# A change to a kernel

A Trainium2 kernel in raw Bass. Each change is traced through the code before it is run; then its result is given, and at the end why.

## The inputs

From the reference program:

~~~python
D_MODEL = 1024
BATCH = 1
SEQ = 256
DEPTH = 2
GRID_W = 64
CTX_LEN = 256
N_HEADS_A = 4
DH_A = 64
DV_A = 2 * DH_A
WIDTH_A = N_HEADS_A * DV_A
N_HEADS_B = 4
DK_B = 64
DV_B = 64
WIDTH_BK = N_HEADS_B * DK_B
WIDTH_B = N_HEADS_B * DV_B
FN_GROUPS = 4
FN_GROUP_DIM = 64
WIDTH_C = FN_GROUPS * FN_GROUP_DIM
MIX_WIDTH = WIDTH_A + WIDTH_B + WIDTH_C
PROJ_SIZES = (WIDTH_A, WIDTH_A, WIDTH_A, WIDTH_BK, WIDTH_BK, WIDTH_BK, WIDTH_B, WIDTH_B, WIDTH_C)
PROJ_WIDTH = 3 * WIDTH_A + 3 * WIDTH_BK + 2 * WIDTH_B + WIDTH_C
D_FF = 2816
CONV_W = 3
Q_BLOCK = 128
CHUNK = 64
ROPE_BASE = 10000.0
EPS = 1e-6
N_MIXERS = 2
CONV_EXPAND = 2
CONV_WIDTH = D_MODEL * CONV_EXPAND
CONV_K = 3
HEAD_DIM = 64
HEADS_PER_GROUP = D_MODEL // HEAD_DIM
DILATED_GROUPS = ((128, 1), (512, 4), (2048, 16))
N_GROUPS = len(DILATED_GROUPS)
ATTN_WIDTH = HEADS_PER_GROUP * HEAD_DIM
QKV_COLS = N_GROUPS * 3 * ATTN_WIDTH
BLOCK = 128
N_BUCKETS = 32
MAX_DISTANCE = 2048
N_CONV_LAYERS = (DEPTH + 1) // 2
def setup_inputs(seed=0):
    out = dict(first_inputs(seed))
    for name, value in second_inputs(seed + 1).items():
        if name != "x":
            out[name + "_2"] = value
    return out
def setup_inputs(seed=0):
    import zlib
    import numpy as np
    out = dict(_drawn_inputs(seed))
    spreads = {}
    factors = {'lam_qk': 4.407,
     'subln_w': 3.04,
     'hgrn_norm_w': 6.316,
     'conv_b': 4.745,
     'attn_norm_2': 2.802,
     'attn_q_gain_2': 6.793,
     'attn_k_gain_2': 6.529}
    for name, (base, spread) in spreads.items():
        noise = np.random.default_rng([zlib.crc32(name.encode()), seed]).standard_normal(out[name].shape)
        drawn = base * np.exp(spread * noise) if base else spread * noise
        out[name] = __import__('jax').numpy.asarray(drawn.astype(out[name].dtype))
    for name, factor in factors.items():
        out[name] = (out[name] * factor).astype(out[name].dtype)
    return out
~~~

## The kernel

This version passes the check below. Parts that the changes do not touch are left out, as marked.

~~~python
import math
from contextlib import ExitStack
import numpy as np
import concourse.bass as bass
from concourse import mybir
F32 = mybir.dt.float32
F32R = mybir.dt.float32r
U8 = mybir.dt.uint8
ALU = mybir.AluOpType
ACT = mybir.ActivationFunctionType
AX = mybir.AxisListType
P = 128
DM = 1024
KT = DM // P
SEQ = 256
NT = 4
# ... lines 17 to 19 left out
DFF = 2816
FT = DFF // P
CEXP = 2048
ET = CEXP // P
NG = 3
# ... lines 25 to 34 stand in the diff
def scan_matrices():
# ... lines 36 to 103 left out
class Signal:
    def __init__(self, sem, keys):
        self.sem = sem
        self.count = {k: i + 1 for i, k in enumerate(keys)}
    def after(self, key):
        return self.count[key]
# ... lines 110 to 115 left out
def program(nc, A, wide_c, mask_c, hot_c, tab_c, out):
# ... lines 117 to 121 left out
    with ctx:
# ... lines 123 to 129 left out
        ht_r = at_top("mixer_scratch", KT * 512, F32, SLOTS * SLOT)
        ht_b = at_top("mixer_scratch_2", KT * 512, F32, SLOTS * SLOT + KT * 512)
        ring_hi = sb("weights_high", HIGH * SLOT, F32R)
        res = sb("residual", NT * DM)
        arena = sb("arena", 12288)
        mg = sb("merge_and_gates", 6144)
# ... lines 136 to 163 left out
        HF = arena[:, 0:FT * 512].rearrange("p (f n) -> p f n", f=FT)
# ... lines 165 to 207 left out
        SE = ht_r[:, 2048:2568].rearrange("p (b n) -> p b n", b=2)
        KD = ht_r[:, 2568:3080].rearrange("p (b n) -> p b n", b=2)
        rope_t = scr[:, 1536:2048].rearrange("p (b n) -> p b n", b=2)
# ... lines 211 to 219 stand in the diff
        n_t = scr[:, 1024:2048].rearrange("p (b n) -> p b n", b=2)
# ... lines 221 to 232 left out
        slot_in = [sem(f"slot_in{i}") for i in range(SLOTS)]
        slot_part = sem("slot_read_part_way")
        read_at, parts_read = [], [0]
        full = sem("psum_full")
# ... lines 237 to 249 left out
        def S(name, keys):
            return Signal(sem(name), keys)
# ... lines 252 to 268 left out
        def units(li):
            out_ = []
# ... lines 271 to 276 stand in the diff
        z_ready = S("z_ready", [u for u in UN if is_full(*u)])
# ... lines 278 to 282 left out
        def att_units(li):
            return [(t, h) for t in (range(NT) if li == 0 else range(2, NT)) for h in range(NH_A)]
# ... lines 285 to 290 left out
        FK = [(li, f) for li in range(DEPTH) for f in range(FT)]
        f_mid = S("ff_centre", [(li, 2 * f2 + j, a) for li in range(DEPTH) for f2 in range(FT // 2) for a in range(2) for j in range(2)])
        f_exp = S("ff_silu", FK)
        f_out = S("ff_product", FK)
# ... lines 295 to 301 left out
        BU = [(h, t) for h in range(NH) for t in range(2)]
# ... lines 303 to 307 left out
        def column(rows_ap, n, halves=False):
            c0 = ncol[0]
            ncol[0] += n
            done = 0
# ... lines 312 to 320 left out
        for li in range(DEPTH):
# ... lines 322 to 343 left out
        def pcol(key, j=0):
# ... lines 345 to 354 left out
        FILL = {"start": [(0, n) for n in range(8)],
                ("w_in", 0): [(0, n) for n in range(8, 20)],
                ("w_up", 0): [(0, n) for n in range(20, 24)] + [(1, n) for n in range(8)],
                ("w_in", 1): [(1, n) for n in range(8, 20)],
# ... lines 359 to 364 stand in the diff
            return FILL[stage][n - 1:n] if n else []
        def plan_ada(li, n):
            by_columns(("ada", li, n), A["w_ada"][li, :, :], 256 * n)
        W_IN = [("qa", 0, 0), ("qa", 1, 256), ("ka", 0, 512), ("ka", 1, 768), ("va", 0, 1024), ("va", 1, 1024),
                ("ihgh", 0, 2304), ("ihgh", 1, 2304), ("qh", 0, 1536), ("uf", 0, 2816), ("zz", 0, 1792), ("zz", 1, 1792)]
        DOWN = [(4 * i, min(4, FT - 4 * i)) for i in range((FT + 3) // 4)]
        for n in range(8):
            plan_ada(0, n)
        for li in range(DEPTH):
# ... lines 374 to 392 left out
        C_IN = (1, 2, 3, 0)
# ... lines 394 to 418 left out
        for li in range(DEPTH):
# ... lines 420 to 430 left out
        def bank(key, n=512):
# ... lines 432 to 436 left out
        def taken_after(key):
            return taken_of(key), group[key] // BANKS + 1
# ... lines 439 to 444 stand in the diff
# ... lines 445 to 447 left out
        def _(pe):
# ... lines 449 to 480 left out
            def norm(N):
                first = True
                for k in range(KT):
                    o = open_group((N, k))
                    for t in norm_tiles(N):
                        if first:
                            pe.wait_ge(scaled.sem, scaled.after((N, t)))
# ... lines 488 to 490 left out
            def wait_normed(N):
                pe.wait_ge(ht_done.sem, ht_done.after((N, KT - 1)))
            def ada(li, n):
                wh, wl = halves(weights(("ada", li, n)), KT)
                o = open_group(("ada", li, n))
                for k in range(KT):
                    pe.matmul(o[0:4, 0:256], cond[:, k, :], wh[:, k, :], start=(k == 0), stop=False)
                    last = pe.matmul(o[0:4, 0:256], cond[:, k, :], wl[:, k, :], start=False, stop=(k == KT - 1))
                last.then_inc(full, 1)
                release()
            def ada_spread(li, n):
                pe.wait_ge(*taken_after(("ada", li, n)))
# ... lines 503 to 535 left out
            def w_in(li):
                live = range(NT) if li == 0 else range(2, NT)
                xcols = slice(0, 512) if li == 0 else slice(256, 512)
                wait_normed(("n1", li))
                n = 0
                def after():
                    for lj in fill(("w_in", li), n):
                        ada(*lj)
                    for lj in spread(("w_in", li), n):
                        ada_spread(*lj)
# ... lines 546 to 583 left out
            def fourier(li):
                streams = (0, 1) if li == 0 else (1,)
                pe.wait_ge(s_wf, 16 * (li + 1))
                for s in streams:
# ... lines 588 to 601 left out
                    pe.wait_ge(*taken_after(("f2", li, s)))
# ... lines 603 to 608 left out
            def hgrn(li):
# ... lines 610 to 632 left out
                def apply(i):
                    d, t = un[i]
                    b = i % 2
                    if is_full(li, i):
# ... lines 637 to 641 left out
                        for lp in range(4):
                            for par in range(2):
                                o = open_group(("S", li, i, lp, par))
                                r = slice(64 * par, 64 * par + 64)
                                for lv in range(2):
                                    level = 2 * lp + lv
                                    for p in range(2):
# ... lines 649 to 651 left out
                                        else:
# ... lines 653 to 660 stand in the diff
                                pe.wait_ge(*taken_after(("SU", li, i - 2)))
                            for p in range(2):
                                h = 2 * p + par
                                last = pe.matmul(o[:, p * 64:(p + 1) * 64], ACC[:, d, par, p, :], IH[:, t, h * 64:(h + 1) * 64],
# ... lines 665 to 679 left out
# ... lines 680 to 686 stand in the diff
# ... lines 687 to 689 left out
            def attention(li):
                au = att_units(li)
# ... lines 692 to 694 left out
                for t in range(NT):
                    pe.wait_ge(*taken_after(("va", li, t)))
                U = len(au)
                for st in range(U + 3):
# ... lines 699 to 713 left out
                    if 0 <= st - 2 < U:
# ... lines 715 to 719 left out
                        for j in range(nj):
                            last = pe.matmul(o[:, 0:P], AT[:, u % 2, j * P:(j + 1) * P], VA[:, j, h * P:(h + 1) * P],
                                             start=(j == 0), stop=(j == nj - 1))
                        last.then_inc(full, 1)
                    if 0 <= st - 3 < U:
                        u = st - 3
# ... lines 726 to 731 stand in the diff
                    pe.wait_ge(*taken_after(("oT", li, u)))
                for p in range(2):
                    pe.wait_ge(*taken_after(("rec", li, p)))
# ... lines 735 to 767 left out
            def ffn(li):
                xcols = slice(0, 512) if li == 0 else slice(256, 512)
                live = range(NT) if li == 0 else range(2, NT)
                norm(("n2", li))
                wait_normed(("n2", li))
# ... lines 773 to 790 left out
            for n in range(9):
                for lj in fill("start", n):
                    ada(*lj)
                for lj in spread("start", n):
                    ada_spread(*lj)
            for li in range(DEPTH):
# ... lines 797 to 804 stand in the diff
            wait_normed(("cn", 0))
            for e in range(ET // 2):
                for q in C_IN:
# ... lines 808 to 821 left out
            wait_normed(("an", 0))
# ... lines 823 to 855 left out
            U = len(BU)
# ... lines 857 to 900 left out
        def _(sp):
            sp.dma_start(wide[:, :], wide_c).then_inc(s_const, 16)
            sp.dma_start(arena[:, 0:2 * LEVELS * P], mask_c).then_inc(s_const, 16)
# ... lines 904 to 907 left out
            for n, (key, src) in enumerate(plan):
                if n >= SLOTS:
                    sp.wait_ge(*read_at[n - SLOTS])
                _, k, m = src.shape
                sp.dma_start(slot(n)[:, 0:k * m].rearrange("p (k n) -> p k n", k=k), src).then_inc(slot_in[n % SLOTS], 16)
# ... lines 913 to 919 left out
        def _(pool):
# ... lines 921 to 925 left out
            def pow_norm(N):
                for t in norm_tiles(N):
# ... lines 928 to 941 stand in the diff
# ... lines 942 to 946 left out
# ... lines 947 to 954 stand in the diff
                pool.wait_ge(res_new.sem, res_new.after(("w_down", li)))
# ... lines 956 to 977 left out
        def _(act):
# ... lines 979 to 984 left out
            def split_next():
                n = next_slot[0]
                if n == len(plan):
                    return
                next_slot[0] += 1
                used = plan[n][1].shape[1] * plan[n][1].shape[2]
                act.wait_ge(slot_in[n % SLOTS], 16 * (n // SLOTS + 1))
                if n >= HIGH:
                    act.wait_ge(*read_at[n - HIGH])
                act.activation(hi_slot(n)[:, 0:used], slot(n)[:, 0:used], ACT.Copy).then_inc(hi_in.sem, 1)
            def norm(N):
                for t in norm_tiles(N):
# ... lines 997 to 1002 left out
                    elif t == norm_tiles(N)[0]:
                        act.wait_ge(res_new.sem, res_new.after({("n2", 0): ("w_out", 0), ("n1", 1): ("w_down", 0), ("n2", 1): ("w_out", 1),
# ... lines 1005 to 1011 left out
                for k in range(KT):
                    act.wait_ge(full, full_after((N, k)))
                    if k >= 2:
                        act.wait_ge(ht_done.sem, ht_done.after((N, k - 2)))
                    x, v = bank((N, k)), n_t[:, k % 2, :]
                    if N[0] in ("n1", "n2"):
                        m = 0 if N[0] == "n1" else 2
                        if 0 in norm_tiles(N):
                            act.activation(v[:, 0:256], x[:, 0:256], ACT.Identity, scale=nscale[:, k, 1:2],
                                           bias=modt[:, N[1], m, k, 1:2]).then_inc(scalar_step, line.one())
                        act.activation(v[:, 256:512], x[:, 256:512], ACT.Identity, scale=nscale[:, k, 0:1],
# ... lines 1023 to 1028 stand in the diff
                act.activation(grow[:, ADA_NO[li, n] % 2, :], bank(key)[0:4, 0:256], ACT.Copy).then_inc(taken_of(key), 1)
            def w_in(li):
                lo = 0 if li == 0 else 256
# ... lines 1032 to 1038 left out
                for n, (name, h, _) in enumerate(W_IN):
# ... lines 1040 to 1053 left out
                    elif name == "qh":
                        for p in range(2):
                            evict(("qh", li, p), QH[:, p, lo:512], 512 - lo)
# ... lines 1057 to 1066 stand in the diff
                act.wait_ge(scalar_step, line.n)
# ... lines 1068 to 1081 left out
                        act.activation(BG[:, t, :], BG[:, t, :], ACT.Ln, bias=1.0).then_inc(b_soft.sem, 1)
# ... lines 1083 to 1088 stand in the diff
                    for f in range(2):
                        evict(("f1", li, s, f), FS[:, f, :], 512)
                    evict(("f2", li, s), YT4, 512)
# ... lines 1092 to 1095 left out
            def hgrn(li):
                def gates(i):
                    b = i % 2
                    if is_full(li, i):
                        for p in range(2):
                            for hf in range(2):
                                key = ("E", li, i, p, hf)
                                act.wait_ge(full, full_after(key))
                                if i >= 2 and is_full(li, i - 2):
                                    act.wait_ge(full, full_after(("O", li, i - 2, 1)))
                                act.activation(XE[b][:, p, 4 * hf:4 * hf + 4, :],
                                                         bank(key).rearrange("p (l n) -> p l n", l=4), ACT.Exp).then_inc(taken_of(key), 1)
                    if i < 6:
                        key = ("suf", li, i)
                        act.wait_ge(full, full_after(key))
                        if i >= 2:
                            act.wait_ge(*taken_after(("SU", li, i - 2)))
                        act.activation(SE[:, b, 0:258], bank(key, 258), ACT.Exp).then_inc(taken_of(key), 1)
                gates(0)
# ... lines 1115 to 1120 stand in the diff
                    act.wait_ge(full, full_after(("rec", li, 1)))
                    act.activation(MT[:, 4 + p, lo:512], bank(key)[:, lo:512], ACT.Copy).then_inc(taken_of(key), 1)
            def attention(li):
                au = att_units(li)
                U = len(au)
                lam_init = 0.8 - 0.6 * math.exp(-0.3 * li)
                for st in range(U + 3):
                    if st < U:
                        u = st
                        t, h = au[u]
# ... lines 1131 to 1147 left out
                    if 0 <= st - 2 < U:
# ... lines 1149 to 1155 left out
                        act.activation(ON[:, u % 2, :], bank(("av", li, u), P), ACT.Square,
                                       scale=1.0 / math.sqrt(128.0), accum_out=ossq[:, b]).then_inc(o_sq.sem, 1)
                    if 0 <= st - 3 < U:
                        u = st - 3
                        t, h = au[u]
# ... lines 1161 to 1166 stand in the diff
                    act.wait_ge(full, full_after(last_read))
                elif n >= 2:
                    act.wait_ge(*read_at[item[FS_KEYS[FS_KEYS.index(key) - 2]]])
                act.activation(HH[:, b:b + nrow, lo:lo + X.shape[2]], X[:, r0:r0 + nrow, :], ACT.Copy).then_inc(part_hi.sem, 1)
            def ffn(li):
# ... lines 1172 to 1177 stand in the diff
                            f = 2 * f2 + j
                            if f2:
                                act.wait_ge(f_out.sem, f_out.after((li, f - 2)))
                            key = ("u", li, f, a)
# ... lines 1182 to 1199 stand in the diff
                evict(("cols", c), cols[:, c * P:c * P + n], n)
            act.wait_ge(*taken_after(("cols", 0)))
# ... lines 1202 to 1209 stand in the diff
            for li in range(DEPTH):
# ... lines 1211 to 1223 stand in the diff
            norm(("cn", 0))
            for e2 in range(ET // 2):
                for q in C_IN:
                    for j in range(2):
                        e = 2 * e2 + j
# ... lines 1229 to 1231 left out
                        if q == 1:
                            if e >= 2:
                                act.wait_ge(c_out.sem, c_out.after(e - 2))
# ... lines 1235 to 1245 stand in the diff
                for key in four:
# ... lines 1247 to 1255 left out
            for g, a, j in A_IN:
# ... lines 1257 to 1275 left out
                    pend = []
# ... lines 1277 to 1283 stand in the diff
                    h, t = BU[u]
# ... lines 1285 to 1304 left out
        def _(dve):
            line = Line()
            next_slot = [0]
            def split_next():
                n = next_slot[0]
                if n == len(plan):
                    return
                next_slot[0] += 1
                used = plan[n][1].shape[1] * plan[n][1].shape[2]
                dve.wait_ge(hi_in.sem, hi_in.after(split_keys[n]))
                dve.tensor_tensor(slot(n, ring_lo)[:, 0:used], slot(n)[:, 0:used], hi_slot(n)[:, 0:used], ALU.subtract).then_inc(lo_in.sem, 1)
            def norm(N):
                m = {"n1": 0, "n2": 2}.get(N[0])
                if m is not None:
                    dve.tensor_scalar(nscale, modt[:, N[1], m + 1, :, :], 1.0, None, ALU.add).then_inc(vector_step, line.one())
# ... lines 1320 to 1323 left out
                for t in norm_tiles(N):
                    dve.wait_ge(row_scale.sem, row_scale.after((N, t)))
                    if N == ("fn", 0):
                        if t == 2:
                            dve.wait_ge(s_fw, 16)
                        done = vector_step if t == 2 else res_new.sem
                        dve.scalar_tensor_tensor(RES[:, t, :], RES[:, t, :], rstd[:, t:t + 1], GB[:, 0, :],
                                                 ALU.mult, ALU.mult).then_inc(done, line.one() if t == 2 else 1)
# ... lines 1332 to 1335 left out
                lo = 0 if 0 in norm_tiles(N) else 256
                for k in range(KT):
                    v = n_t[:, k % 2, lo:512]
                    dve.wait_ge(*taken_after((N, k)))
# ... lines 1340 to 1345 stand in the diff
                if sec in GATES:
                    if q == 0:
                        seen_gb[0] += 32 if li == 0 else 16
                        dve.wait_ge(s_gb, seen_gb[0])
                    for s in range(2 if li == 0 else 1):
                        k2 = ("gb", li, n, s)
                        dve.wait_ge(full, full_after(k2))
                        d = GB[:, s, q * 256:(q + 1) * 256]
                        dve.tensor_tensor(d, bank(k2, 256), d, ALU.add).then_inc(taken_of(k2), 1)
                else:
                    m = {0: 0, 1: 1, 3: 2, 4: 3}[sec]
                    key = ("mc", li, n)
                    dve.wait_ge(full, full_after(key))
                    c0 = col["b_ada", li] + 2 * n
                    bb = cols[:, c0:c0 + 2].unsqueeze(2).to_broadcast([P, 2, 2])
                    dve.tensor_tensor(modt[:, li, m, 2 * q:2 * q + 2, :], bank(key, 4).rearrange("p (k s) -> p k s", s=2), bb,
                                      ALU.add).then_inc(taken_of(key), 1)
                    dve.wait_ge(*taken_after(key))
            def w_in(li):
                if li:
# ... lines 1366 to 1370 left out
                    dve.wait_ge(vector_step, line.n)
# ... lines 1372 to 1378 stand in the diff
                                dve.wait_ge(full, full_after(key))
                                b = hd % 2
                                dve.tensor_tensor(rope_t[:, b, :], bank(key, 256), sinT, ALU.mult).then_inc(vector_step, line.one())
# ... lines 1382 to 1392 stand in the diff
                for t in range(NT):
# ... lines 1394 to 1396 left out
                    done = vector_step if li else g_ready.sem
                    dve.scalar_tensor_tensor(GL[:, t, :], z, 0.0, SP[:, t, :], ALU.min,
                                             ALU.subtract).then_inc(done, line.one() if li else 1)
# ... lines 1400 to 1409 left out
                if li:
                    dve.wait_ge(vector_step, line.n)
# ... lines 1412 to 1417 stand in the diff
                    d, t = un[i]
                    b = i % 2
                    if is_full(li, i):
# ... lines 1421 to 1445 left out
                def apply(i):
                    d, t = un[i]
                    b = i % 2
                    if is_full(li, i):
                        for lp in range(4):
                            dve.wait_ge(full, full_after(("S", li, i, lp, 1)))
                            for lv in range(2):
# ... lines 1453 to 1461 left out
# ... lines 1462 to 1467 stand in the diff
                            o = OREC[:, t, :].rearrange("p (q a n) -> p q a n", q=2, a=2)[:, :, par, :]
# ... lines 1469 to 1496 left out
# ... lines 1497 to 1503 stand in the diff
                for t in live:
# ... lines 1505 to 1508 left out
# ... lines 1509 to 1514 stand in the diff
# ... lines 1515 to 1517 left out
# ... lines 1518 to 1523 stand in the diff
                lam_init = 0.8 - 0.6 * math.exp(-0.3 * li)
                for st in range(U + 3):
                    if st < U:
                        u = st
                        t, h = au[u]
                        n = 256 if t < 2 else 512
                        b = u % 2
                        for c in range(2):
                            dve.wait_ge(full, full_after(("s", li, u, c)))
# ... lines 1533 to 1538 stand in the diff
                        dve.reciprocal(arec[:, b, :], asum[:, b, :]).then_inc(vector_step, line.one())
                        dve.wait_ge(vector_step, line.n)
                        dve.tensor_tensor(arec[:, b, 1:2], arec[:, b, 1:2], neglam[:, li:li + 1], ALU.mult).then_inc(vector_step, line.one())
                        dve.tensor_scalar(E2[:, b, 0, 0:n], E2[:, b, 0, 0:n], arec[:, b, 0:1], None, ALU.mult).then_inc(vector_step, line.one())
                        dve.wait_ge(vector_step, line.n)
                        dve.scalar_tensor_tensor(E2[:, b, 0, 0:n], E2[:, b, 1, 0:n], arec[:, b, 1:2],
                                                                       E2[:, b, 0, 0:n], ALU.mult, ALU.add).then_inc(a_ready.sem, 1)
                    if 0 <= st - 2 < U:
                        u = st - 2
                        b = u % 2
# ... lines 1549 to 1554 stand in the diff
                    dve.wait_ge(full, full_after(key))
                    r = RES[:, t, c * 512:(c + 1) * 512]
                    if not gated:
                        dve.tensor_tensor(r, bank(key), r, ALU.add).then_inc(taken_of(key), 1)
                        continue
# ... lines 1560 to 1568 left out
            def split_rows(X, key, n, r0, nrow, lo):
                b = 4 * (n % 2)
                dve.wait_ge(part_hi.sem, part_hi.after(key))
                c = slice(lo, lo + X.shape[2])
                dve.tensor_tensor(HL[:, b:b + nrow, c], X[:, r0:r0 + nrow, :], HH[:, b:b + nrow, c], ALU.subtract).then_inc(part_lo.sem, 1)
            def ffn(li):
                norm(("n2", li))
                lo = 0 if li == 0 else 256
                live = range(NT) if li == 0 else range(2, NT)
                w = 512 - lo
                ns = w // 256
                def conv(f, a):
# ... lines 1581 to 1584 left out
                    dve.scalar_tensor_tensor(o3[:, :, 1:256], u3[:, :, 0:255], pcol(("cw", li, 0), a * FT + f),
                                             o3[:, :, 1:256], ALU.mult, ALU.add).then_inc(vector_step, line.one())
                    dve.wait_ge(vector_step, line.n)
# ... lines 1588 to 1609 stand in the diff
                add_out(("w_down", li), live, 1, True, res_new)
            dve.wait_ge(s_const, 32)
            dve.tensor_copy(masks[:, :], arena[:, 0:2 * LEVELS * P]).then_inc(s_mask, 1)
            dve.memset(EPS_COL, EPS).then_inc(s_eps, 1)
            dve.wait_ge(s_small, 16 * len(small_ins))
            for li in range(DEPTH):
                for a in range(2):
                    dve.tensor_tensor_reduce(out=lam_tmp, in0=lam_rows[:, li, 2 * a, :], in1=lam_rows[:, li, 2 * a + 1, :],
# ... lines 1618 to 1625 stand in the diff
# ... lines 1626 to 1634 left out
            for n in range(9):
                for lj in fill("start", n):
                    split_next()
                for lj in spread("start", n):
                    ada(*lj)
# ... lines 1640 to 1647 stand in the diff
                    split_rows(MT[:, :, lo:512], ("w_out", li, 0, r0), n, r0, 4, lo)
# ... lines 1649 to 1656 stand in the diff
            norm(("cn", 0))
            for e2 in range(ET // 2):
                for q in C_IN:
                    for j in range(2):
# ... lines 1661 to 1673 left out
                        if q == 0:
                            dve.wait_ge(*taken_after(("c", e, 3)))
                            dve.wait_ge(full, full_after(key))
# ... lines 1677 to 1686 stand in the diff
            dve.wait_ge(full, full_after("vec"))
            dve.tensor_copy(vec, bank("vec")[0:NG * NH, 0:384]).then_inc(taken_of("vec"), 1)
            norm(("an", 0))
# ... lines 1690 to 1699 left out
            for g, a, j in A_IN:
# ... lines 1701 to 1710 left out
# ... lines 1711 to 1717 stand in the diff
# ... lines 1718 to 1789 left out
~~~

## The check

Each version is built for the chip and then run in the instruction-level simulator with its race detector on. The run must end, and the outputs must be finite and agree with the reference within bounds. A version can fail by a data race, a semaphore race, a deadlock, NaN or inf, wrong values, a read of memory that it has not written, or a refusal by the build. The simulator fills memory that was never written with NaN and refuses most reads of bytes that still belong to an earlier tile.

## Change 1, to the kernel above

~~~diff
--- before.py
+++ after.py
@@ -25,10 +25,10 @@
 NH = 16
 LEVELS = 8
 BANKS = 8
-SLOTS = 4
+SLOTS = 3
 SLOT = KT * 256
 SMALL = 364
-HIGH = 2
+HIGH = 3
 NEG = -1.0e30
 def level_block(level):
     return 2 ** (level - 1)
@@ -211,9 +211,9 @@
         FS = ht_r[:, 0:1024].rearrange("p (f n) -> p f n", f=2)
         YT4 = ht_r[:, 1024:1536].rearrange("p (f n) -> p f n", f=2)
         wf = scr[:, 3072:3584].rearrange("p (f n) -> p f n", f=2)
-        E2 = ht_r[:, 0:2048].rearrange("p (b c n) -> p b c n", b=2, c=2)
-        AT = ht_r[:, 2048:3072].rearrange("p (b n) -> p b n", b=2)
-        ON = ht_r[:, 3072:3328].rearrange("p (b n) -> p b n", b=2)
+        E2 = ht_b[:, 2048:4096].rearrange("p (b c n) -> p b c n", b=2, c=2)
+        AT = arena[:, 6144:7168].rearrange("p (b n) -> p b n", b=2)
+        ON = ht_r[:, 3080:3336].rearrange("p (b n) -> p b n", b=2)
         wo_t = scr[:, 0:1024].rearrange("p (b n) -> p b n", b=2)
         grow = mg[0:4, 3584:4096].rearrange("p (b n) -> p b n", b=2)
         cond = cond_t[:, :].rearrange("p (k s) -> p k s", k=KT)
@@ -271,6 +271,7 @@
             for f, b in ((0, 1), (1, 0), (2, 3), (3, 2)):
                 out_ += [(0, f), (1, b)]
             return out_
+        HGRN_STEPS = 20
         UN = [(li, i) for li in range(DEPTH) for i in range(8)]
         def is_full(li, i):
             return li == 0 or i >= 4
@@ -359,6 +360,8 @@
                 ("w_up", 1): [(1, n) for n in range(20, 24)]}
         def fill(stage, n):
             return FILL[stage][n:n + 1]
+        def owed(N):
+            return {"n1": 2 * N[1], "n2": 2, "cn": 2, "an": 2}[N[0]]
         def spread(stage, n):
             if stage[0] == "w_in" and n in (9, 10):
                 return FILL[stage][8:10] if n == 9 else []
@@ -439,6 +442,15 @@
         def backwards(ap):
             *dims, (step, count) = ap.ap
             return bass.AP(tensor=ap.tensor, offset=ap.offset + step * (count - 1), ap=[*[list(d) for d in dims], [-step, count]])
+        def weave(hgrn_steps, att_steps, total):
+            done = 0
+            for n, _ in enumerate(hgrn_steps):
+                while done < total * (n + 1) // HGRN_STEPS:
+                    next(att_steps)
+                    done += 1
+            assert n + 1 == HGRN_STEPS and done == total
+        def mixer_steps(li):
+            return len(att_units(li)) + 3
         def cols_of(t):
             return slice(t * P, (t + 1) * P)
         def stream_of(t):
@@ -653,8 +665,11 @@
                                             zk_ = zq_ = XE[b][r, p, level - 1, :]
                                         last = pe.matmul(o[:, c:c + P], zk_, zq_, start=True, stop=True)
                                 last.then_inc(full, 1)
+                    yield
+                    if is_full(li, i):
                         for par in range(2):
                             o = open_group(("O", li, i, par))
+                            r = slice(64 * par, 64 * par + 64)
                             r = slice(64 * par, 64 * par + 64)
                             pe.wait_ge(*taken_after(("S", li, i, 3, par)))
                             if i >= 2:
@@ -680,7 +695,11 @@
                 for i in range(8):
                     if i + 1 < 8:
                         gates(i + 1)
-                    apply(i)
+                    yield from apply(i)
+                    yield
+                for _ in range(4):
+                    yield
+            def merge_rec(li):
                 for p in range(2):
                     o = open_group(("rec", li, p))
                     for t in (range(NT) if li == 0 else range(2, NT)):
@@ -726,6 +745,7 @@
                         pe.wait_ge(*taken_after(("av", li, u)))
                         o = open_group(("oT", li, u))
                         pe.transpose(o[:, 0:P], ON[:, u % 2, :], ident).then_inc(full, 1)
+                    yield
             def w_out(li):
                 live = range(NT) if li == 0 else range(2, NT)
                 for u in range(len(att_units(li))):
@@ -797,8 +817,8 @@
                 norm(("n1", li))
                 w_in(li)
                 fourier(li)
-                hgrn(li)
-                attention(li)
+                weave(hgrn(li), attention(li), mixer_steps(li))
+                merge_rec(li)
                 w_out(li)
                 ffn(li)
             norm(("cn", 0))
@@ -928,14 +948,24 @@
                     pool.wait_ge(squared.sem, squared.after((N, t)))
                     root(rstd[:, t:t + 1], ssq[:, t:t + 1]).then_inc(row_scale.sem, 1)
             def hgrn_roots(li):
+                for _ in range(16):
+                    yield
                 for t in (range(NT) if li == 0 else range(2, NT)):
                     pool.wait_ge(rec_sum.sem, rec_sum.after((li, t)))
                     root(hrstd[:, t, :], hssq[:, t, :]).then_inc(og_exp.sem, 1)
+                for _ in range(4):
+                    yield
             def att_roots(li):
-                for u in range(len(att_units(li))):
+                U = len(att_units(li))
+                for st in range(U + 3):
+                    u = st - 2
+                    if not 0 <= u < U:
+                        yield
+                        continue
                     pool.wait_ge(o_sq.sem, o_sq.after((li, u)))
                     b = slice(u % 2, u % 2 + 1)
                     root(orstd[:, b], ossq[:, b]).then_inc(o_rs.sem, 1)
+                    yield
             def gate_bias(li, g):
                 row = A["b_ada"][li, (2 + 3 * g) * DM:(3 + 3 * g) * DM]
                 for s in range(2 if li == 0 else 1):
@@ -947,8 +977,7 @@
             pool.dma_start(wf, A["w_fnet"][0, :, :].rearrange("(f p) n -> p f n", p=P)).then_inc(s_wf, 16)
             for li in range(DEPTH):
                 pow_norm(("n1", li))
-                hgrn_roots(li)
-                att_roots(li)
+                weave(hgrn_roots(li), att_roots(li), mixer_steps(li))
                 pool.wait_ge(res_new.sem, res_new.after(("w_out", li)))
                 gate_bias(li, 1)
                 pow_norm(("n2", li))
@@ -1023,6 +1052,8 @@
                                        bias=modt[:, N[1], m, k, 0:1]).then_inc(taken_of((N, k)), 1)
                     else:
                         act.activation(v[:, 256:512], x[:, 256:512], ACT.Copy, scale=pcol(N, k)).then_inc(taken_of((N, k)), 1)
+                for n in range(owed(N)):
+                    split_next()
             def ada(li, n):
                 key = ("ada", li, n)
                 act.wait_ge(full, full_after(key))
@@ -1057,10 +1088,11 @@
                     elif name == "uf":
                         for t in (range(NT) if li == 0 else range(2, NT)):
                             evict(("uf", li, t), UF[:, t, :], 256)
-                    split_next()
                     for lj in fill(("w_in", li), n):
                         ada(*lj)
-                        split_next()
+                    if n < len(W_IN) - 1:
+                        for _ in range(2):
+                            split_next()
                 for t in range(NT):
                     act.wait_ge(full, full_after(("zz", li, t)))
                     act.activation(SP[:, t, :], bank(("zz", li, t)), ACT.Abs).then_inc(scalar_step, line.one())
@@ -1083,6 +1115,8 @@
                 for t in range(NT):
                     act.wait_ge(*taken_after(("zz", li, t)))
                     act.activation(KTOK[:, t, :], KTOK[:, t, :], ACT.Exp).then_inc(k_ready.sem, 1)
+                for _ in range(2):
+                    split_next()
             def fourier(li):
                 act.wait_ge(g_ready.sem, g_ready.after((li, NT - 1)))
                 for s in ((0, 1) if li == 0 else (1,)):
@@ -1115,6 +1149,11 @@
                 for i in range(8):
                     if i + 1 < 8:
                         gates(i + 1)
+                    yield
+                    yield
+                for _ in range(4):
+                    yield
+            def merge_rec(li):
                 for p in range(2):
                     key = ("rec", li, p)
                     lo = 0 if li == 0 else 256
@@ -1161,6 +1200,7 @@
                         act.wait_ge(full, full_after(("oT", li, u)))
                         act.activation(MT[:, h, cols_of(t)], bank(("oT", li, u), P), ACT.Copy,
                                                            scale=pcol(("subln", li))).then_inc(taken_of(("oT", li, u)), 1)
+                    yield
             def split_rows(X, key, n, r0, nrow, lo, last_read=None):
                 b = 4 * (n % 2)
                 if n == 0 and last_read is not None:
@@ -1172,6 +1212,11 @@
                 norm(("n2", li))
                 lo = 0 if li == 0 else 256
                 w = 512 - lo
+                keys = [(("w_down", li, c, r0), r0, nrow) for c in range(2) for r0, nrow in DOWN]
+                def part_rows(n):
+                    key, r0, nrow = keys[n]
+                    act.wait_ge(f_out.sem, f_out.after((li, r0 + nrow - 1)))
+                    split_rows(HF[:, :, lo:512], key, n, r0, nrow, lo, ("u", li, FT - 1, 1))
                 for f2 in range(FT // 2):
                     for a in range(2):
                         for j in range(2):
@@ -1182,18 +1227,21 @@
                             act.wait_ge(full, full_after(key))
                             act.activation(FC[:, j, a, 0:w], bank(key, w), ACT.Identity, scale=pcol(("cw", li, 1), a * FT + f),
                                            bias=pcol(("cb", li), a * FT + f)).then_inc(f_mid.sem, 1)
-                        split_next()
                         for lj in fill(("w_up", li), 2 * f2 + a):
                             ada(*lj)
                             split_next()
+                        if 2 * f2 + a < FT - 1:
+                            split_next()
+                    if 2 * f2 + 2 == FT:
+                        for n in range(2):
+                            part_rows(n)
                     for j in range(2):
                         f = 2 * f2 + j
                         act.wait_ge(*taken_after(("u", li, f, 0)))
                         act.activation(FC[:, j, 2, 0:w], FC[:, j, 0, 0:w], ACT.Silu).then_inc(f_exp.sem, 1)
-                keys = [(("w_down", li, c, r0), r0, nrow) for c in range(2) for r0, nrow in DOWN]
-                for n, (key, r0, nrow) in enumerate(keys):
-                    act.wait_ge(f_out.sem, f_out.after((li, r0 + nrow - 1)))
-                    split_rows(HF[:, :, lo:512], key, n, r0, nrow, lo, ("u", li, FT - 1, 1))
+                split_next()
+                for n in range(2, 2 * len(DOWN)):
+                    part_rows(n)
                     split_next()
             for c in range((NCOL + P - 1) // P):
                 n = min(P, NCOL - c * P)
@@ -1202,8 +1250,8 @@
             act.activation(csil.rearrange("p s k -> p (s k)"), cols[:, 0:16], ACT.Silu).then_inc(s_silu, 1)
             act.wait_ge(lam_sum, 2 * DEPTH)
             act.activation(lam2, lam2, ACT.Exp).then_inc(lam_exp, 1)
-            split_next()
-            split_next()
+            for n in range(HIGH):
+                split_next()
             for n in range(8):
                 ada(0, n)
                 split_next()
@@ -1211,13 +1259,13 @@
                 norm(("n1", li))
                 w_in(li)
                 fourier(li)
-                hgrn(li)
-                attention(li)
+                weave(hgrn(li), attention(li), mixer_steps(li))
+                merge_rec(li)
                 act.wait_ge(*taken_after(("oT", li, len(att_units(li)) - 1)))
                 for n, r0 in enumerate((0, 4)):
                     lo = 0 if li == 0 else 256
                     split_rows(MT[:, :, lo:512], ("w_out", li, 0, r0), n, r0, 4, lo)
-                for n in range(4):
+                for n in range(2):
                     split_next()
                 ffn(li)
             norm(("fn", 0))
@@ -1235,11 +1283,13 @@
                             act.activation(CC[:, j, 0, :], bank(key, 256), ACT.Copy).then_inc(taken_of(key), 1)
                         if q == 3:
                             act.activation(CC[:, j, 1, :], bank(key, 256), ACT.Silu).then_inc(taken_of(key), 1)
-                    split_next()
+                    if (e2, q) != (ET // 2 - 1, C_IN[-1]):
+                        split_next()
             for n, (c, (r0, nrow)) in enumerate([(c, part) for c in range(2) for part in C_OUT]):
                 act.wait_ge(c_out.sem, c_out.after(r0 + nrow - 1))
                 split_rows(YC, ("c_out", c, r0), n, r0, nrow, 256, ("c", ET - 1, 0))
-                split_next()
+                if n:
+                    split_next()
             norm(("an", 0))
             pend = []
             def scales_of(four):
@@ -1277,7 +1327,8 @@
                 elif j % 2:
                     for t in range(2):
                         evict(("v2", g, j // 2, t), V2[:, g, t, j // 2 * 512:(j // 2 + 1) * 512], 512)
-                split_next()
+                if (g, j) != ("z", 3):
+                    split_next()
             for st in range(len(BU) + 1):
                 if st < len(BU):
                     u = st
@@ -1340,6 +1391,8 @@
                     dve.tensor_copy(HH[:, k, lo:512], v).then_inc(vector_step, line.one())
                     dve.wait_ge(vector_step, line.n)
                     dve.tensor_tensor(HL[:, k, lo:512], v, HH[:, k, lo:512], ALU.subtract).then_inc(ht_done.sem, 1)
+                for n in range(owed(N)):
+                    split_next()
             seen_gb = [0]
             def ada(li, n):
                 key, sec, q = ("ada", li, n), n // 4, n % 4
@@ -1372,7 +1425,9 @@
                     dve.tensor_tensor(lb_rows[:, 0, :], lb_rows[:, 1, :], lb_rows[:, 0, :], ALU.subtract).then_inc(vector_step, line.one())
                     dve.wait_ge(vector_step, line.n)
                 for n, (name, h, _) in enumerate(W_IN):
-                    if name == "va" and h == 0:
+                    for lj in spread(("w_in", li), n):
+                        ada(*lj)
+                    if n == 3:
                         for name2, X in (("qa", QA), ("ka", KA)):
                             for hd in range(NH_A):
                                 key = ("rot", name2, li, hd)
@@ -1382,11 +1437,9 @@
                                 dve.tensor_tensor(X[:, hd, 256:512], X[:, hd, 256:512], cosT, ALU.mult).then_inc(vector_step, line.one())
                                 dve.wait_ge(vector_step, line.n)
                                 dve.tensor_tensor(X[:, hd, 256:512], X[:, hd, 256:512], rope_t[:, b, :], ALU.add).then_inc(taken_of(key), 1)
-                    split_next()
-                    for lj in fill(("w_in", li), n):
-                        split_next()
-                    for lj in spread(("w_in", li), n):
-                        ada(*lj)
+                    if n < len(W_IN) - 1:
+                        for _ in range(2):
+                            split_next()
                 for lj in spread(("w_in", li), len(W_IN)):
                     ada(*lj)
                 dve.wait_ge(full, full_after(("zz", li, NT - 1)))
@@ -1412,6 +1465,8 @@
                     for t in range(NT):
                         dve.wait_ge(b_soft.sem, b_soft.after((li, t)))
                         dve.tensor_tensor(GL[:, t, :], GL[:, t, :], BG[:, t, :], ALU.add).then_inc(g_ready.sem, 1)
+                for _ in range(2):
+                    split_next()
             def hgrn(li):
                 un = units(li)
                 def gates(i):
@@ -1462,6 +1517,8 @@
                                 dve.wait_ge(vector_step, line.n)
                             for par in range(2):
                                 dve.wait_ge(*taken_after(("S", li, i, lp, par)))
+                    yield
+                    if is_full(li, i):
                         for par in range(2):
                             key = ("O", li, i, par)
                             dve.wait_ge(full, full_after(key))
@@ -1497,7 +1554,8 @@
                 for i in range(8):
                     if i + 1 < 8:
                         gates(i + 1)
-                    apply(i)
+                    yield from apply(i)
+                    yield
                 live = range(NT) if li == 0 else range(2, NT)
                 for par in range(2):
                     dve.wait_ge(*taken_after(("O", li, 7, par)))
@@ -1509,6 +1567,7 @@
                     dve.wait_ge(vector_step, line.n)
                     dve.tensor_reduce(hssq[:, t, :], tf.rearrange("p (h n) -> p h n", h=4), AX.X, ALU.add).then_inc(rec_sum.sem, 1)
                     dve.wait_ge(rec_sum.sem, rec_sum.after((li, t)))
+                yield
                 for t in live:
                     o = OREC[:, t, :]
                     o4 = o.rearrange("p (h n) -> p h n", h=4)
@@ -1518,6 +1577,10 @@
                     dve.tensor_tensor(o4, o4, hw[:, li, :].unsqueeze(1).to_broadcast([P, 4, 64]), ALU.mult).then_inc(vector_step, line.one())
                     dve.wait_ge(vector_step, line.n)
                     dve.tensor_tensor(o, o, GH[:, t, :], ALU.mult).then_inc(rec_ready.sem, 1)
+                    if t % 2:
+                        yield
+                for _ in range(3 - len(live) // 2):
+                    yield
             def attention(li):
                 au = att_units(li)
                 U = len(au)
@@ -1533,6 +1596,11 @@
                             dve.tensor_reduce(arec[:, b, c:c + 1], bank(("s", li, u, c), n), AX.X, ALU.max).then_inc(vector_step, line.one())
                         dve.wait_ge(vector_step, line.n)
                         dve.tensor_scalar(amax[:, b, :], arec[:, b, :], -0.125, None, ALU.mult).then_inc(a_max.sem, 1)
+                    if 0 <= st - 1 < U:
+                        u = st - 1
+                        t, h = au[u]
+                        n = 256 if t < 2 else 512
+                        b = u % 2
                         dve.wait_ge(a_max.sem, a_max.after((li, u)))
                         for c in range(2):
                             dve.wait_ge(*taken_after(("s", li, u, c)))
@@ -1549,6 +1617,7 @@
                         dve.wait_ge(o_rs.sem, o_rs.after((li, u)))
                         dve.tensor_scalar(ON[:, b, :], bank(("av", li, u), P), orstd[:, b:b + 1],
                                                               1.0 - lam_init, ALU.mult, ALU.mult).then_inc(taken_of(("av", li, u)), 1)
+                    yield
             def add_out(name, live, c, gated, signal=None):
                 for i, t in enumerate(live):
                     key = (*name, c, t)
@@ -1588,22 +1657,30 @@
                     dve.scalar_tensor_tensor(o3[:, :, 0:255], u3[:, :, 1:256], pcol(("cw", li, 2), a * FT + f),
                                              o3[:, :, 0:255], ALU.mult, ALU.add).then_inc(taken_of(key), 1)
                     dve.wait_ge(*taken_after(key))
+                keys = [(("w_down", li, c, r0), r0, nrow) for c in range(2) for r0, nrow in DOWN]
+                def part_rows(n):
+                    key, r0, nrow = keys[n]
+                    split_rows(HF[:, :, lo:512], key, n, r0, nrow, lo)
                 for f2 in range(FT // 2):
                     for a in range(2):
                         for j in range(2):
                             conv(2 * f2 + j, a)
-                        split_next()
+                        for lj in spread(("w_up", li), 2 * f2 + a):
+                            ada(*lj)
                         for lj in fill(("w_up", li), 2 * f2 + a):
                             split_next()
-                        for lj in spread(("w_up", li), 2 * f2 + a):
-                            ada(*lj)
+                        if 2 * f2 + a < FT - 1:
+                            split_next()
+                    if 2 * f2 + 2 == FT:
+                        for n in range(2):
+                            part_rows(n)
                     for j in range(2):
                         f = 2 * f2 + j
                         dve.wait_ge(f_exp.sem, f_exp.after((li, f)))
                         dve.tensor_tensor(HF[:, f, lo:512], FC[:, j, 2, 0:w], FC[:, j, 1, 0:w], ALU.mult).then_inc(f_out.sem, 1)
-                keys = [(("w_down", li, c, r0), r0, nrow) for c in range(2) for r0, nrow in DOWN]
-                for n, (key, r0, nrow) in enumerate(keys):
-                    split_rows(HF[:, :, lo:512], key, n, r0, nrow, lo)
+                split_next()
+                for n in range(2, 2 * len(DOWN)):
+                    part_rows(n)
                     split_next()
                     if n == len(DOWN) + 2:
                         add_out(("w_down", li), live, 0, True)
@@ -1618,8 +1695,8 @@
                                              scale=1.0, scalar=0.0, op0=ALU.mult, op1=ALU.add,
                                              accum_out=lam2[:, li, a:a + 1]).then_inc(lam_sum, 1)
                     dve.wait_ge(lam_sum, 2 * li + a + 1)
-            split_next()
-            split_next()
+            for n in range(HIGH):
+                split_next()
             dve.wait_ge(lam_exp, 1)
             for li in range(DEPTH):
                 dve.tensor_tensor(neglam[:, li:li + 1], lam2[:, li, 1:2], lam2[:, li, 0:1], ALU.subtract).then_inc(vector_step, line.one())
@@ -1640,8 +1717,7 @@
             for li in range(DEPTH):
                 norm(("n1", li))
                 w_in(li)
-                hgrn(li)
-                attention(li)
+                weave(hgrn(li), attention(li), mixer_steps(li))
                 live = range(NT) if li == 0 else range(2, NT)
                 lo = 0 if li == 0 else 256
                 for n, r0 in enumerate((0, 4)):
@@ -1649,8 +1725,6 @@
                 for n in range(2):
                     split_next()
                 add_out(("w_out", li), live, 0, True)
-                for n in range(2):
-                    split_next()
                 add_out(("w_out", li), live, 1, True, res_new)
                 ffn(li)
             norm(("fn", 0))
@@ -1677,10 +1751,12 @@
                             dve.tensor_tensor(s_, bank(key, 256), s_, ALU.mult).then_inc(taken_of(key), 1)
                             dve.wait_ge(*taken_after(key))
                             dve.tensor_tensor(YC[:, e, :], s_, cv, ALU.mult).then_inc(c_out.sem, 1)
-                    split_next()
+                    if (e2, q) != (ET // 2 - 1, C_IN[-1]):
+                        split_next()
             for n, (c, (r0, nrow)) in enumerate([(c, part) for c in range(2) for part in C_OUT]):
                 split_rows(YC, ("c_out", c, r0), n, r0, nrow, 256)
-                split_next()
+                if n:
+                    split_next()
                 if n == len(C_OUT) + 2:
                     add_out(("c_out",), (2, 3), 0, False)
             add_out(("c_out",), (2, 3), 1, False)
@@ -1711,7 +1787,8 @@
                 elif a == 2 and j == 0:
                     scale(pend)
                     pend = []
-                split_next()
+                if (g, j) != ("z", 3):
+                    split_next()
             for st in range(len(BU) + 2):
                 if st < len(BU):
                     u = st
~~~

### Trace

1. The diff, hunk by hunk.
 - Constants: `SLOTS` 4→3, `HIGH` 2→3.
 - Views: `E2` to `ht_b[:, 2048:4096]`, `AT` to `arena[:, 6144:7168]`, `ON` to `ht_r[:, 3080:3336]`.
 - Helpers: `HGRN_STEPS`, `owed`, `weave`, `mixer_steps`.
 - PE: `hgrn` and `attention` become generators; the `rec` merge becomes `merge_rec`.
 - Pool: `hgrn_roots` and `att_roots` are woven.
 - Act: `owed` splits after `norm`, moved splits in `w_in`, woven mixers, `part_rows` in `ffn`.
 - DVE: the same, with the rotary step at `n == 3`, `spread` first in each trip, and the softmax scaling one step later.
 - Tail stages: some `split_next` calls dropped.

2. Space. `ring_hi` grows by 2048 fp32 columns (8 KiB). The tops at `SLOTS * SLOT` and `SLOTS * SLOT + KT * 512` fall by the same 2048 columns. There is no net growth on the printed lines.

3. Generator counts, since `weave` asserts them. PE: each `apply` yields once and its caller once, 8×2=16, plus 4, is 20. Act: 8×2+4=20. Pool: 16+4=20. DVE: 16, one after `hssq`, then for 4 live tiles 2 odd `t` yields plus 3-2=1, total 20. For 2 live tiles it is 1 yield plus 3-1=2, total 20. Attention yields once per `st`, 16+3=19 or 8+3=11 times, on all four engines. Pool's early `continue` also yields. Both asserts hold, and nothing printed follows the last attention yield.

4. Could the third split deadlock? Start: 3+8 splits, total 11, items 0..10. In `w_in(0)` trip n PE uses items 8+2n and 9+2n; entering it DVE has split up to 10+2n. Act then splits 11+2n and 12+2n, needing reads of 8+2n and 9+2n, just finished by PE. Trip 0: 11, 12 need 8, 9. Trip 5: 21, 22 need 18, 19. Trip 10: 31, 32 need 28, 29. Trip 11 adds none, and the closing pair 33, 34 needs 30, 31. That closes.

5. `spread` at DVE trip n now precedes its splits. PE needs item 9+2n before that spread, and DVE already has 10+2n. At n=9, `FILL[8:10]` needs item 27, and 28 is split. At n=12 item 31 is needed, and 32 is split. No cycle.

6. The rotary step at `n == 3`: DVE has split through item 16 and served the spread of ada entry 2. PE needs item 15 to finish trip 3, and item 16 is the first `va` weight. PE's exact place for the `rot` matmuls is left out. A place at the head of trip 4 is served.

7. `w_out` holds items 32..35. Two splits, 35 and 36, need reads 32 and 33, both in column half 0, before any `add_out`. The `n2` norm adds 37, 38, needing 34 and 35. `ffn` enters with total 39 and 36 items consumed. With 12 fills and 21 ordinary splits the total is 72 against 70 consumed. `split_next` for item 72 needs 69, the last `w_up` item.

8. `part_rows(0)` and `(1)` run before the last products: they need `f_out` of f=3 and f=7, long done, and `n == 0` waits on `full` for `("u", li, 21, 1)`, so PE has finished with HH. Trip n≥2 splits 71+n, needing read 68+n, which is w_down item n-2, already demanded by `split_rows`. Total 83 against 82; `owed(("n1", 1))` gives 85, again three ahead. Layer 1 ends at 149 against 148, and `cn` makes 151.

9. Tail: 32 convolution items with 31 splits give 182 against 180. `c_out` skips n=0, and trip n needs item n-2 read, as before. The skipped `("z", 3)` split leaves two ahead, the old depth, provided it is the last `A_IN` entry; `A_IN` is left out.

10. Does `owed(("fn", 0))` raise a KeyError? The Act norm loop would wait on `full_after((N, k))` for a group PE never opens, since PE has no `norm(("fn", 0))`. Therefore `fn` must leave `norm` before the new tail in the hidden lines of the passing kernel.

11. Woven dependencies. PE chunk 2i issues gates(i+1) and the S groups; Act takes E and DVE takes S in their own chunk 2i. O belongs to chunk 2i+1 on PE and DVE. Act's gates(i+1) wants `("O", li, i-1, 1)`, chunk 2i-1. In attention step st DVE does max(st), scaling(st-1), then waits `o_rs` for st-2. PE's transpose of st-1 uses `a_ready` from that middle part, then av(st-2), Act's Square, and Pool's root. Each taker stands at the same or an earlier schedule point, so a bank reopened eight groups later is freed by work that does not depend on that opening. The `full` and bank counts follow PE's new order. No cycle appears.

12. Pool's chunk 16 waits `rec_sum`, made in DVE chunk 16; DVE chunk 17 then uses `og_exp`. `merge_rec` follows the whole weave. These orders agree.

13. Softmax buffers under the delay: `arec[b]` for u=st was last used at st-2, whose scaling ran at step st-1. `amax[b]` is overwritten only after DVE waited for `taken_after(("s", li, st-2, c))`. `E2[b]` depends on PE's transposes of st-2; the printed `a_ready` chain suits that, though the Act lines are left out. The Trainium skill warns that same-engine read-after-write needs a wait; `wait_ge(a_max...)` and `wait_ge(vector_step, line.n)` are retained.

14. Does attention overwrite live hgrn data? In `ht_r`, SE is 2048:2568, KD 2568:3080, ON 3080:3336: adjacent, disjoint. E2 leaves `ht_r` for the upper half of `ht_b`. AT takes arena 6144:7168. The owners of that arena strip, and of XE, ACC and OREC, are in left-out lines, so neither an overlap nor its absence can be shown. `MT[:, 0:4]` is now written while hgrn runs; its overlap is unprinted as well.

15. DMA reuse with three slots: SP waits `read_at[n - SLOTS]`, PE's read following both splits of that slot, and `slot_in[n % SLOTS]` has one transfer in flight. As the skill's DMA page says, only the full 16 means the data landed, and Act waits for 16*(n//3+1). The ring is sound.

16. Weighing: the split counts, yields and bank orders all close. The riskiest access is `AT` in arena 6144:7168 beside a running hgrn; for its neighbours in `ht_r` the disjoint ranges 2568:3080 and 3080:3336 close it, while the arena owner stays unprinted. No printed line shows a fault, so a pass is the forecast, with a race through a hidden alias the main remaining risk.

Verdict before the run: it passes the check (chance of passing: 75 in 100).

### Result

The version failed with a data race.

~~~text
RaceCondition: Single-core race (core 0)
READ(merge_and_gates) without proper synchronization with prior op WRITE(merge_and_gates) which is Activation instruction #251, but this READ is only synchronized with Activation instructions through #250.
Prior Instruction I-13368 : ACT Activation wait:S[psum_full]>=313 out=[dt.float32@merge_and_gates_set+2048:[[6144, 128], [1, 512]]] in=[dt.float32@acc_set+3584:[[4096, 128], [1, 512]], 0, 1, 0] func=ActivationFunctionType.Copy  update:S[psum_taken7]++1
Current Instruction I-13373 : ACT Activation out=[dt.float32r@normed_t_high_51_set+2048:[[4096, 128], [1, 2048]]] in=[dt.float32@merge_and_gates_set+2048:[[6144, 128], [1, 2048]], 0, 1, 0] func=ActivationFunctionType.Copy  update:S[products_high_ready]++1
~~~

## Trying a fix

The WRITE is Activation #251, I-13368: `merge_rec(0)` at p=0 copies bank 7 into `MT[:, 4, 0:512]`, column 4*512 = 2048, and raises `psum_taken7`. The READ is I-13373: Act's `split_rows` with `r0` 4, reading 2048 columns from 2048, rows 4 to 7. Act has waited only through #250. Its printed wait names the last `oT` eviction. Before the change the rec copies came first, so that wait on a later Act instruction covered them. The change's `merge_rec(li)` after `weave` places both copies behind the eviction that is waited for. The p=1 copy into row 5 has the same gap, though the message names only p=0. A repair needs completion waits for both rec copies before `r0` 4. Beside the `oT` wait they serve both layers. DVE's `split_rows` follows `part_hi`, so it inherits them.

~~~diff
--- before.py
+++ after.py
@@ -1263,4 +1263,6 @@
                 merge_rec(li)
                 act.wait_ge(*taken_after(("oT", li, len(att_units(li)) - 1)))
+                for p in range(2):
+                    act.wait_ge(*taken_after(("rec", li, p)))
                 for n, r0 in enumerate((0, 4)):
                     lo = 0 if li == 0 else 256
~~~

Act now waits for its own copies into MT rows 4 and 5 before either `split_rows` call reads MT. Both copies precede the waits in Act's order and need only PE's `rec` groups, so no cycle arises, and no split or bank count moves. Layer 0's mixers had already reached this point. The remaining risk is a second fault further on: the moved `ffn` parts, layer 1's weave, or the tail's split counts, which rest partly on left-out lines. Chance of passing: 80 in 100.

The patched version passed the check.

The pass confirms that waits for the two `rec` copies close the race; the patched version was not run on a chip. The patch cures it and keeps the weave. "A repair needs completion waits for both rec copies" is too strong: one for `("rec", li, 1)`, the younger copy on Act, covers both. Standing before the loop, the waits also hold the `r0 = 0` split, which reads rows 0 to 3; between the splits would do.

## Why change 1 failed

The deciding rule is the check's: for a ScalarE access after ScalarE's own write, a wait or an explicit drain must reach that write. Before the change nothing named the `rec` copies here; the `oT` wait protected them because the eviction it names came after them. The Trainium skill's VectorE page measures stale same-engine reads, including a ScalarE accumulator output, but one intervening VectorE op removed the staleness there. Here the second copy and the first split stand between, so harm on a chip is unclear.

The trace in hindsight. Step 12 went wrong: "`merge_rec` follows the whole weave. These orders agree." It took the consumers of the `rec` rows to be still ordered, and no step checked the `oT` wait and the `split_rows` calls after `merge_rec(li)` in the ScalarE caller; step 7 counted only the splits there. For `w_out`, `split_rows` gets no `last_read` and its `n` is only 0 or 1, so it adds no wait of its own.

Step 13 cited the same-engine warning but tested it only on the softmax buffers. Step 14 noticed `MT`, but only the attention rows `MT[:, 0:4]` and only as a hidden alias; the fault was in the other four rows. Step 16 therefore ranked the wrong access as the riskiest. Its "No printed line shows a fault" was false too: the moved copies, the older `oT` wait and the split that reads their rows are all printed. The yield counts in step 3 and the split counts in steps 4 and 7 to 9 hold, and the patched version leaves them as they are.

To carry over. When a producer moves behind another stage on the same engine, check each later wait that used to cover it by being on a younger instruction. Recheck every reader of its output against the new order.
